# A change to a kernel

A Trainium2 kernel in Tile for eight cores. Each change is traced through the code before it is run; then its result is given, and at the end why.

## The inputs

From the reference program:

~~~python
D_MODEL = 2048
BATCH = 1
SEQ = 256
DEPTH = 1
GRID_W = 64
CTX_LEN = 256
HEAD_DIM = 128
N_Q_HEADS = 16
N_KV_HEADS = 4
Q_PER_KV = N_Q_HEADS // N_KV_HEADS
ATTN_WIDTH = N_Q_HEADS * HEAD_DIM
KV_WIDTH = N_KV_HEADS * HEAD_DIM
N_FOURIER_GROUPS = 4
FOURIER_GROUP_DIM = 256
FOURIER_WIDTH = N_FOURIER_GROUPS * FOURIER_GROUP_DIM
N_BRANCHES = 2
Q_END = ATTN_WIDTH
K_END = Q_END + KV_WIDTH
V_END = K_END + KV_WIDTH
F_END = V_END + FOURIER_WIDTH
IN_WIDTH = F_END + N_BRANCHES * D_MODEL
D_FF = 4 * D_MODEL
N_MOD = 6
Q_BLOCK = 128
ROPE_THETA = 10000.0
ROPE_AXIS_PAIRS = HEAD_DIM // 4
EPS = 1e-6
kernel_name = 'hybrid_gqa_fnet_adaln_prefix_block'
_drawn_inputs = setup_float32
def setup_float32(seed: int = 0) -> dict:
    key = jax.random.key(0)
    ks = jax.random.split(key, 17)
    def nrm(k, shape, scale):
        return jax.random.normal(k, shape, dtype=jnp.float32) * scale
    return {
        'x': nrm(ks[0], (BATCH, SEQ, D_MODEL), 1.0),
        'c': nrm(ks[1], (BATCH, D_MODEL), 1.0),
        'ctx': nrm(ks[2], (BATCH, CTX_LEN, D_MODEL), 1.0),
        'c_ctx': nrm(ks[3], (D_MODEL,), 1.0),
        'w_ada': nrm(ks[4], (DEPTH, D_MODEL, N_MOD * D_MODEL), 0.5 * D_MODEL ** -0.5),
        'b_ada': nrm(ks[5], (DEPTH, N_MOD * D_MODEL), 0.02),
        'norm1_g': 1.0 + nrm(ks[6], (DEPTH, D_MODEL), 0.02),
        'w_in': nrm(ks[7], (DEPTH, D_MODEL, IN_WIDTH), D_MODEL ** -0.5),
        'q_norm_g': 1.0 + nrm(ks[8], (DEPTH, HEAD_DIM), 0.02),
        'k_norm_g': 1.0 + nrm(ks[9], (DEPTH, HEAD_DIM), 0.02),
        'w_attn_o': nrm(ks[10], (DEPTH, ATTN_WIDTH, D_MODEL), ATTN_WIDTH ** -0.5),
        'w_fourier': nrm(ks[11], (DEPTH, FOURIER_WIDTH, D_MODEL), FOURIER_WIDTH ** -0.5),
        'w_out': nrm(ks[12], (DEPTH, D_MODEL, D_MODEL), D_MODEL ** -0.5),
        'norm2_g': 1.0 + nrm(ks[13], (DEPTH, D_MODEL), 0.02),
        'w1': nrm(ks[14], (DEPTH, D_MODEL, D_FF), D_MODEL ** -0.5),
        'w2': nrm(ks[15], (DEPTH, D_FF, D_MODEL), D_FF ** -0.5),
        'final_norm_g': 1.0 + nrm(ks[16], (D_MODEL,), 0.02),
    }
def setup_float32(seed=0):
    import zlib
    import numpy as np
    out = dict(_drawn_inputs(seed))
    spreads = {}
    factors = {'ctx': 6.324,
     'norm1_g': 8.0,
     'q_norm_g': 8.0,
     'k_norm_g': 8.0,
     'norm2_g': 5.904,
     'final_norm_g': 2.914}
    for name, (base, spread) in spreads.items():
        noise = np.random.default_rng([zlib.crc32(name.encode()), seed]).standard_normal(out[name].shape)
        drawn = base * np.exp(spread * noise) if base else spread * noise
        out[name] = jnp.asarray(drawn.astype(out[name].dtype))
    for name, factor in factors.items():
        out[name] = (out[name] * factor).astype(out[name].dtype)
    return out
def setup_inputs():
    return {k: jnp.asarray(v).astype(jnp.bfloat16) for k, v in setup_float32(0).items()}
~~~

## The kernel

This version passes the check below.

~~~python
import numpy as np
import concourse.bass as bass
from concourse import mybir
from concourse.libnrt import PhysicalAddress, get_dma_mask_from_physical, logical_to_physical_core_id
AX = ("core_a", "core_b", "hbm")
BF = mybir.dt.bfloat16
F16 = mybir.dt.float16
F32 = mybir.dt.float32
ACTF = mybir.ActivationFunctionType
OP = mybir.AluOpType
EPS = 1e-6
def input_shard_spec():
    return {
        "x": (None, None, AX),
        "ctx": (None, None, AX),
        "norm1_g": (None, AX),
        "norm2_g": (None, AX),
        "final_norm_g": (AX,),
        "w_attn_o": (None, None, AX),
        "w_fourier": (None, None, AX),
        "w_out": (None, None, AX),
        "w1": (None, None, AX),
        "w2": (None, AX, None),
    }
def _tables():
    p = np.arange(128)
    ident = np.eye(128)
    perm = np.zeros((128, 128))
    for i in range(64):
        perm[2 * i + 1, 2 * i] = -1.0
        perm[2 * i, 2 * i + 1] = 1.0
    inv = 1.0 / (10000.0 ** (np.arange(32) / 32.0))
    t = np.arange(256)
    ang = np.concatenate([(t // 64)[:, None] * inv, (t % 64)[:, None] * inv], axis=1)
    cos = np.repeat(np.cos(ang), 2, axis=1).T
    sin = np.repeat(np.sin(ang), 2, axis=1).T
    th = 2.0 * np.pi * ((t[:, None] * t[None, :]) % 256) / 256.0
    C, S = np.cos(th) / 16.0, np.sin(th) / 16.0
    seq = np.concatenate([C, S], axis=1)[0:128]
    a = np.concatenate([ident, perm], axis=1).astype(np.float16)
    ex = np.zeros((128, 2, 4))
    ex[:, 0] = [-0.5, 1.0, 0.0, 1.0]
    ex[:, 1] = [0.0, 0.0, 1.0, -1.0]
    b = np.concatenate([cos, sin], axis=1).astype(np.float16)
    return a, ex.reshape(128, 8).astype(np.float32), b, seq.astype(np.float16)
def _target(arm, r):
    ph = logical_to_physical_core_id(arm.logical - arm.logical % 8 + r, arm.node_id_4)
    pa = PhysicalAddress.from_phys(ph, node_id=arm.node_id_4)
    return dict(pid=pa.pnc, routing_id=pa.rid, dma_engine_mask=get_dma_mask_from_physical(int(arm) % 128, ph))
def kernel(tc, ins, outs):
    nc = tc.nc
    G = [list(range(8))]
    ET = mybir.EngineType
    SYNC = mybir.DependencyInfo(mybir.DependencyClass.Sync, mybir.DependencyReason.DATA)
    pid = nc.sync.partition_id()
    out = outs[0]
    ta, tex, tb, tseq = [nc.inline_tensor(t, name=f"tab{i}") for i, t in enumerate(_tables())]
    def kt(ap):
        return ap.rearrange("(t p) c -> p t c", p=128)
    def after(inst, *others):
        for o in others:
            tc.add_manual_dep(inst.ins, o.ins.name, SYNC, reason="pace")
        return inst
    with (
        tc.sbuf_pool(name="sb", bufs=1) as sb,
        tc.sbuf_pool(name="wk", bufs=2) as wk,
        tc.psum_pool(name="ps", bufs=8) as psp,
        tc.manual_schedule(engines={ET.PE, ET.SP, ET.Pool, ET.DVE, ET.Activation}),
    ):
        eps_t = sb.tile([128, 1], F32, name="eps_t")
        nc.vector.memset(eps_t[:], EPS)
        eps2k = sb.tile([128, 1], F32, name="eps2k")
        nc.vector.memset(eps2k[:], 2048 * EPS)
        one_t = sb.tile([128, 1], F32, name="one_t")
        nc.vector.memset(one_t[:], 1.0)
        ones = sb.tile([128, 128], BF, name="ones")
        nc.vector.memset(ones[:], 1.0 / 128)
        one8 = sb.tile([8, 128], BF, name="one8")
        nc.vector.memset(one8[:], 1.0)
        def power(dst, src, scale, ex, tmp, n=128):
            nc.scalar.activation(out=tmp, in_=src, func=ACTF.Ln, scale=scale, bias=eps_t[0:n])
            nc.scalar.activation(out=dst, in_=tmp, func=ACTF.Exp, scale=ex)
        def ps():
            return psp.tile([128, 512], F32, name="ps")
        mm = nc.tensor.matmul
        buf = lambda shape, dt, name, tag=None: sb.tile(shape, dt, name=name, **({"tag": tag} if tag else {}))
        xs = buf([128, 4, 256], BF, "xs")
        cst = buf([128, 256], F16, "cst")
        ident, perm = cst[:, 0:128], cst[:, 128:256]
        rows = buf([32, 128], BF, "rows")
        rowsn = buf([8, 128], BF, "rowsn")
        rows6 = buf([6, 256], BF, "rows6")
        r128 = lambda ap: ap.rearrange("(t p) -> t p", p=128)
        nc.scalar.dma_start(out=xs[:, 0:2, :], in_=kt(ins["x"][0]))
        nc.scalar.dma_start(out=xs[:, 2:4, :], in_=kt(ins["ctx"][0]))
        nc.scalar.dma_start(out=cst[:], in_=ta[:, :])
        nc.gpsimd.dma_start(out=rows[0:16], in_=r128(ins["c"][0]))
        nc.gpsimd.dma_start(out=rows[16:32], in_=r128(ins["c_ctx"]))
        nc.scalar.add_instruction(mybir.InstLoadActFuncSet(name=nc.get_next_instruction_name(), act_func_set_id=6, engine=ET.Activation))
        wada1 = buf([128, 16, 512], BF, "wada1", "tA")
        bada = ins["b_ada"][0].rearrange("(s d) -> s d", s=6)
        wada = ins["w_ada"][0].rearrange("k (s d) -> k s d", s=6)
        col = pid * 256
        def load_ada1(s, h, *dep):
            after(nc.sync.dma_start(
                out=wada1[:, 8 * h:8 * h + 8, 256 * s:256 * s + 256],
                in_=kt(wada[1024 * h:1024 * h + 1024, s, bass.ds(col, 256)]),
            ), *dep)
        parpe = nc.tensor.partition_id() % 2
        load_ada1(0, 0)
        nc.sync.dma_start(out=rows6[:], in_=bada[:, bass.ds(col, 256)])
        nc.sync.dma_start(out=rowsn[0:2], in_=r128(ins["norm1_g"][0]))
        load_ada1(0, 1)
        win = ins["w_in"][0]
        kv = pid // 2
        par = pid % 2
        ssq_o, ssq_a = buf([128, 4], F32, "ssq_o"), buf([128, 8, 4], F32, "ssq_a")
        hx_o, hx_a = buf([128, 2, 256], F16, "hx_o"), buf([128, 4096], F16, "hx_a")
        hc_o, hc_a = buf([128, 2, 256], F16, "hc_o"), buf([128, 4128], F16, "hc_a")
        hx_v, hc_v = (b[:, 0:4096].rearrange("p (r j f) -> p r j f", r=8, j=2) for b in (hx_a, hc_a))
        kv_o, kv_a = buf([128, 2, 256], F16, "kv_o"), buf([128, 2, 2, 256], F16, "kv_a")
        fp_o, fp_a = buf([128, 2, 256], F16, "fp_o"), buf([128, 2, 256], F16, "fp_a")
        f_o, f_a = buf([128, 256], F16, "f_o"), buf([128, 8, 256], F16, "f_a")
        o_o = [buf([128, 256], F16, f"o_o{j}") for j in range(2)]
        o_b = buf([128, 4096], F16, "o_b")
        o_a = [o_b[:, 2048 * j:2048 * j + 2048].rearrange("p (r f) -> p r f", r=8) for j in range(2)]
        m_o = [buf([128, 256], F16, f"m_o{j}") for j in range(2)]
        m_a = [buf([128, 8, 256], F16, f"m_a{j}") for j in range(2)]
        h2_o = [buf([128, 256], BF, f"h2_o{j}") for j in range(2)]
        h2_a = [o_b[:, 2048 * j:2048 * j + 2048].bitcast(BF).rearrange("p (r f) -> p r f", r=8) for j in range(2)]
        sq2_o, sq2_a = buf([1, 256], BF, "sq2_o"), buf([8, 256], BF, "sq2_a")
        pt_v = [hx_a[:, 2048 * t:2048 * t + 2048].bitcast(BF).rearrange("p (r f) -> p r f", r=8) for t in range(2)]
        fin_o = buf([128, 2, 258], BF, "fin_o")
        nc.vector.memset(fin_o[:], 0.0)
        nc.vector.memset(hc_a[:, 4096:4128], 0.0)
        fin_v = hc_a[:].bitcast(BF).rearrange("p (t r f) -> p t r f", r=8, t=2)
        shared = [ssq_a, hx_a, hc_a, kv_a, fp_a, f_a, o_b, *m_a, sq2_a]
        with tc.collective(replica_groups=G, shared_outs=[t[:] for t in shared], sems=22) as cc:
            sems = list(cc.sems)
            ap = lambda t: t if isinstance(t, bass.AP) else t[:]
            def gather(dst, src, pat, how="repeat"):
                sem = sems.pop(0)
                dst, src = ap(dst), ap(src)
                inc = cc.remote_dma_broadcast_einops(dst, src, remote_sem=sem, **{how: pat})
                cc.wait_inc(sem, inc, acquire=[dst])
            def pair(moves):
                sem = sems.pop(0)
                n = 0
                for arm in tc.SwitchCoreId([ET.Pool]):
                    r = arm.logical % 8
                    xfers = []
                    for dst, own, mate in moves(r % 2):
                        for src, to, half in ((mate, r ^ 1, 0x00FF), (own, r, 0xFF00)):
                            t = _target(arm, to)
                            xfers.append(bass.RemoteDMATransfer(
                                src=src, dsts=[bass.Dst(dst, rid=t["routing_id"], pnc=t["pid"], write_sem=sem.sem)],
                                dma_engine_mask=t["dma_engine_mask"] & half))
                    n = 8 * len(xfers)
                    cc.remote_dma_fused(xfers)
                cc.wait_inc(sem, n, acquire=[m[0] for c in range(2) for m in moves(c)])
            sq4 = []
            for t in range(4):
                junk = wk.tile([128, 256], BF, name="junk", tag="h256")
                if t < 2:
                    sq4.append(nc.scalar.activation(out=junk[:], in_=xs[:, t, :], func=ACTF.Square, accum_out=ssq_o[:, t:t + 1]))
                else:
                    sq4.append(nc.vector.tensor_tensor_reduce(out=junk[:], in0=xs[:, t, :], in1=xs[:, t, :], op0=OP.mult, op1=OP.add,
                                                              scale=1.0, scalar=0.0, accum_out=ssq_o[:, t:t + 1]))
            load_ada1(1, 0, *sq4)
            load_ada1(1, 1)
            wq = buf([128, 16, 256], BF, "wq", "tB")
            nc.sync.dma_start(out=rowsn[2:4], in_=r128(ins["norm2_g"][0]))
            nc.sync.dma_start(out=rowsn[4:6], in_=r128(ins["final_norm_g"]))
            nc.sync.dma_start(out=rowsn[6:7], in_=r128(ins["q_norm_g"][0]))
            nc.sync.dma_start(out=rowsn[7:8], in_=r128(ins["k_norm_g"][0]))
            wqs = win.rearrange("(r j p) c -> p r j c", j=2, p=128)
            wq4 = wq[:].rearrange("p (r j) c -> p r j c", j=2)
            nc.sync.dma_start(out=wq4[:, :, 0, :], in_=wqs[:, :, 0, bass.ds(col, 256)])
            nc.sync.dma_start(out=wq4[:, 0:4, 1, :], in_=wqs[:, 0:4, 1, bass.ds(col, 256)])
            rope = buf([128, 512], F16, "rope")
            nc.sync.dma_start(out=rope[:], in_=tb[:, :])
            kvx = buf([128, 4], F32, "kvx")
            nc.sync.dma_start(out=kvx[:], in_=tex[:, bass.ds(par * 4, 4)])
            gather(ssq_a, ssq_o, "R p f -> S p R f")
            rp = ps()
            mm(rp[:, 0:32], lhsT=rows[:], rhs=ident[0:32, 0:32], start=True, stop=True)
            vec = buf([128, 52], F32, "vec")
            nc.vector.tensor_copy(vec[:, 0:32], rp[:, 0:32])
            th = buf([128, 32], F32, "th")
            nc.scalar.activation(out=th[:], in_=vec[:, 0:32], func=ACTF.Exp, scale=-1.0)
            nc.vector.tensor_scalar(out=th[:], in0=th[:], scalar1=1.0, scalar2=None, op0=OP.add)
            nc.vector.reciprocal(out=th[:], in_=th[:])
            sil = buf([128, 16, 2], F16, "sil")
            for i in range(2):
                nc.vector.tensor_tensor(out=sil[:, :, i], in0=th[:, 16 * i:16 * i + 16], in1=vec[:, 16 * i:16 * i + 16], op=OP.mult)
            xT = buf([128, 2, 256], F32, "xT")
            xtp = ps()
            for j in range(2):
                for t in range(2):
                    mm(xtp[:, 256 * j + 128 * t:256 * j + 128 * t + 128], lhsT=xs[:, t, 128 * j:128 * j + 128], rhs=ident,
                       start=True, stop=True)
            mp = ps()
            def mod1_part(s, h):
                for i in (2 * s, 2 * s + 1):
                    for k in range(8 * h, 8 * h + 8):
                        mm(mp[:, 2 * i:2 * i + 2], lhsT=wada1[:, k, 128 * i:128 * i + 128], rhs=sil[:, k, :],
                           start=(i == 0 and k == 0), stop=(k == 15), skip_group_check=True)
            mod1_part(0, 0)
            rst = buf([128, 4], F32, "rst")
            nc.vector.tensor_reduce(out=rst[:], in_=ssq_a[:].rearrange("p r f -> p f r"), axis=mybir.AxisListType.X, op=OP.add)
            power(rst[:], rst[:], 1.0 / 2048, -0.5, rst[:])
            dg = buf([128, 4, 128], F16, "dg")
            for t in range(4):
                nc.vector.tensor_scalar(out=dg[:, t, :], in0=ident, scalar1=rst[:, t:t + 1], scalar2=None, op0=OP.mult)
            xh = [[ps() for _ in range(2)] for _ in range(2)]
            for s in range(2):
                for j in range(2):
                    for t in range(2):
                        mm(xh[s][j][:, 128 * t:128 * t + 128],
                           lhsT=xs[:, 2 * s + t, 128 * j:128 * j + 128], rhs=dg[:, 2 * s + t, :], start=True, stop=True)
            mod1_part(0, 1)
            rp2 = ps()
            mm(rp2[:, 0:2], lhsT=rowsn[0:2], rhs=ident[0:2, 0:2], start=True, stop=True)
            for j in range(2):
                mm(rp2[:, 16 + 6 * j:22 + 6 * j], lhsT=rows6[:, 128 * j:128 * j + 128], rhs=ident[0:6, 0:6], start=True, stop=True)
            nc.vector.tensor_copy(vec[:, 32:34], rp2[:, 0:2])
            nc.vector.tensor_copy(vec[:, 40:52], rp2[:, 16:28])
            n1g, n2g, fg = vec[:, 32:34], vec[:, 34:36], vec[:, 36:38]
            qg, kg = vec[:, 38:39], vec[:, 39:40]
            b_v = vec[:, 40:52].rearrange("p (j s) -> p s j", j=2)
            mod1_part(1, 0)
            mod1_part(1, 1)
            mod1 = buf([128, 4, 2], F32, "mod1")
            for i in range(2):
                nc.vector.tensor_tensor(out=mod1[:, :, i].rearrange("p (s j) -> p s j", s=2),
                                        in0=mp[:, 0:8].rearrange("p (s j b) -> p s j b", b=2, j=2)[:, :, :, i],
                                        in1=b_v[:, 0:2, :], op=OP.add)
            g1s = buf([128, 2, 2], F32, "g1s")
            for i in range(2):
                nc.vector.scalar_tensor_tensor(out=g1s[:, i, :], in0=mod1[:, 2:4, i], scalar=1.0, in1=n1g, op0=OP.add, op1=OP.mult)
            def modulated(s, ho, *dep):
                a = nc.vector.tensor_scalar(out=ho[:, 0, :], in0=xh[s][0][:, 0:256], scalar1=g1s[:, s, 0:1], scalar2=mod1[:, 0, s:s + 1],
                                            op0=OP.mult, op1=OP.add)
                b = nc.scalar.activation(out=ho[:, 1, :], in_=xh[s][1][:, 0:256], func=ACTF.Identity,
                                         scale=g1s[:, s, 1:2], bias=mod1[:, 1, s:s + 1])
                return [after(a, *dep), after(b, *dep)]
            hxdone = modulated(0, hx_o)
            for j in range(2):
                gather(hx_v[:, :, j, :], hx_o[:, j, :], "R p f -> S p R f")
            hx = lambda k: hx_v[:, k // 2, k % 2, :]
            hc = lambda k: hc_v[:, k // 2, k % 2, :]
            after(nc.sync.dma_start(out=wq4[:, 4:8, 1, :], in_=wqs[:, 4:8, 1, bass.ds(col, 256)]), *hxdone)
            wkvu = buf([128, 4096], BF, "wkvu", "tC")
            wkv = wkvu[:, 0:2048].rearrange("p (k c) -> p k c", k=16)
            wu = wkvu[:, 2048:4096].rearrange("p (k c) -> p k c", k=8)
            nc.sync.dma_start(out=wkv, in_=kt(win[:, bass.ds(par * 512 + kv * 128 + 2048, 128)]))
            nc.vector.tensor_copy(xT[:].rearrange("p a b -> p (a b)"), xtp[:])
            warm = ps()
            for _ in range(7):
                mm(warm[:], lhsT=ident, rhs=wq[:, 0:2, :].rearrange("p a b -> p (a b)"), start=True, stop=True)
            def norm_sq(p, n):
                sq = wk.tile([128, 512], BF, name="sq", tag="h512", bufs=6)
                nc.scalar.activation(out=sq[:, 0:n], in_=p, func=ACTF.Square)
                return sq
            def norm_rs(sq, n, ex=-0.5):
                sp = ps()
                mm(sp[:, 0:n], lhsT=ones[:], rhs=sq[:, 0:n], start=True, stop=True)
                rs = wk.tile([128, 512], F32, name="rs", tag="f512")
                power(rs[:, 0:n], sp[:, 0:n], 1.0, ex, rs[:, 0:n])
                return rs
            def norm_qn(p, rs, n):
                qn = wk.tile([128, 512], F16, name="qn", tag="h512", bufs=6)
                nc.vector.tensor_tensor(out=qn[:, 0:n], in0=p, in1=rs[:, 0:n], op=OP.mult)
                return qn
            def rope_mm(qn, n, gi):
                rp_ = ps()
                mm(rp_[:, 0:n], lhsT=pmg[:, gi, :], rhs=qn[:, 0:n], start=True, stop=True)
                return rp_
            def rope_vec(qn, rp_, a, gi, dst):
                t1 = wk.tile([128, 256], F16, name="t1", tag="t1", bufs=4)
                t2 = wk.tile([128, 256], F16, name="t2", tag="t1", bufs=4)
                nc.vector.tensor_tensor(out=t1[:], in0=qn[:, a:a + 256], in1=cosg[:, gi, :], op=OP.mult)
                nc.vector.tensor_tensor(out=t2[:], in0=rp_[:, a:a + 256], in1=tabs[gi][1][:, 256:512], op=OP.mult)
                nc.vector.tensor_tensor(out=dst, in0=t1[:], in1=t2[:], op=OP.add)
            qT = buf([128, 2, 256], F16, "qT")
            qp = ps()
            qmm = []
            for h in range(2):
                for j in range(2):
                    for k in range(h, 16, 2):
                        qmm.append(mm(qp[:, 256 * j:256 * j + 256], lhsT=wq[:, k, 128 * j:128 * j + 128], rhs=hx(k),
                                   start=(k == 0 and j == 0), stop=(k == 15), skip_group_check=True))
            hcdone = modulated(1, hc_o, qmm[0])
            for j in range(2):
                gather(hc_v[:, :, j, :], hc_o[:, j, :], "R p f -> S p R f")
            after(nc.sync.dma_start(out=wu, in_=wqs[:, :, par, bass.ds(kv * 256 + 3072, 256)]), *hcdone)
            dseq = buf([128, 2, 512], F16, "dseq")
            nc.sync.dma_start(out=dseq[:, 0, :], in_=tseq[:, :])
            q_sq = norm_sq(qp[:], 512)
            rp3 = ps()
            mm(rp3[:, 0:8], lhsT=rowsn[:], rhs=ident[0:8, 0:8], start=True, stop=True)
            nc.vector.tensor_copy(vec[:, 34:40], rp3[:, 2:8])
            cosg = buf([128, 2, 256], F16, "cosg")
            pmg = buf([128, 2, 128], F16, "pmg")
            kvg = buf([128, 1], F32, "kvg")
            nc.vector.scalar_tensor_tensor(out=kvg[:], in0=kg, scalar=kvx[:, 1:2], in1=kvx[:, 2:3], op0=OP.mult, op1=OP.add)
            ropekv = buf([128, 512], F16, "ropekv")
            nc.vector.tensor_scalar(out=ropekv[:, 0:256], in0=rope[:, 0:256], scalar1=kvx[:, 1:2], scalar2=kvx[:, 2:3], op0=OP.mult, op1=OP.add)
            nc.vector.tensor_scalar(out=ropekv[:, 256:512], in0=rope[:, 256:512], scalar1=kvx[:, 1:2], scalar2=None, op0=OP.mult)
            tabs = ((qg, rope), (kvg[:], ropekv))
            for i, (g, tab) in enumerate(tabs):
                sc = 1.0 if i else 128.0 ** -0.5
                nc.vector.tensor_scalar(out=cosg[:, i, :], in0=tab[:, 0:256], scalar1=g, scalar2=sc, op0=OP.mult, op1=OP.mult)
                nc.vector.tensor_scalar(out=pmg[:, i, :], in0=perm, scalar1=g, scalar2=sc, op0=OP.mult, op1=OP.mult)
            def kv_proj(src):
                p = ps()
                for k in (*range(0, 16, 2), *range(1, 16, 2)):
                    mm(p[:, 0:256], lhsT=wkv[:, k, :], rhs=src(k), start=(k == 0), stop=(k == 15))
                return p
            kp = kv_proj(hx)
            k_sq = norm_sq(kp[:, 0:256], 256)
            q_rs = norm_rs(q_sq, 512)
            q_qn = norm_qn(qp[:], q_rs, 512)
            kcp = kv_proj(hc)
            k_rs = norm_rs(k_sq, 256, kvx[:, 0:1])
            kc_sq = norm_sq(kcp[:, 0:256], 256)
            q_rp = rope_mm(q_qn, 512, 0)
            U = buf([128, 2, 256], F16, "U")
            up = ps()
            def u_part(t):
                for R in range(8):
                    mm(up[:, 256 * t:256 * t + 256], lhsT=hx_v[:, R, parpe, 128 * t:128 * t + 128], rhs=wu[:, R, :],
                       start=(R == 0), stop=(R == 7))
            u_part(0)
            rope_vec(q_qn, q_rp, 0, 0, qT[:, 0, :])
            k_qn = norm_qn(kp[:, 0:256], k_rs, 256)
            kc_rs = norm_rs(kc_sq, 256, kvx[:, 0:1])
            k_rp = rope_mm(k_qn, 256, 1)
            rope_vec(k_qn, k_rp, 0, 1, kv_o[:, 0, :])
            nc.vector.tensor_copy(dseq[:, 1, 0:512:2], dseq[:, 0, 0:512:2])
            u_part(1)
            kvdone = nc.vector.scalar_tensor_tensor(out=kv_o[:, 1, :], in0=kcp[:, 0:256], scalar=kvg[:], in1=kc_rs[:, 0:256],
                                                    op0=OP.mult, op1=OP.mult)
            pair(lambda c: [(kv_a[:, c, :, :], kv_o[:], kv_o[:])])
            kT = kv_a[:, 0, :, :].rearrange("p a b -> p (a b)")
            wg = buf([128, 16, 512], BF, "wg", "tD")
            def load_wg(i, h, *dep):
                after(nc.sync.dma_start(out=wg[:, 8 * h:8 * h + 8, 256 * i:256 * i + 256],
                                        in_=kt(win[1024 * h:1024 * h + 1024, bass.ds(col + 4096 + 2048 * i, 256)])), *dep)
            load_wg(0, 0)
            load_wg(0, 1)
            wf = buf([128, 8, 256], BF, "wf")
            nc.sync.dma_start(out=wf[:, 0:4, :], in_=kt(ins["w_fourier"][0, 0:512]))
            load_wg(1, 0, kvdone)
            load_wg(1, 1)
            nc.sync.dma_start(out=wf[:, 4:8, :], in_=kt(ins["w_fourier"][0, 512:1024]))
            wao = buf([128, 16, 256], BF, "wao", "tE")
            def load_wao(h, *dep):
                after(nc.sync.dma_start(out=wao[:, 8 * h:8 * h + 8, :], in_=kt(ins["w_attn_o"][0, 1024 * h:1024 * h + 1024])), *dep)
            load_wao(0)
            gt = buf([128, 2, 512], F32, "gt")
            gps = [None, None]
            def gate_part(i, h, js=(0, 1)):
                if gps[i] is None:
                    gps[i] = ps()
                for j in js:
                    for k in range(8 * h, 8 * h + 8):
                        mm(gps[i][:, 256 * j:256 * j + 256], lhsT=wg[:, k, 256 * i + 128 * j:256 * i + 128 * j + 128], rhs=hx(k),
                           start=(h == 0 and j == 0 and k == 0), stop=(k == 15), skip_group_check=True)
            def sigmoid(i):
                ge = gt[:, i, :]
                nc.vector.tensor_scalar(out=ge, in0=gps[i][:], scalar1=-80.0, scalar2=None, op0=OP.max)
                nc.scalar.activation(out=ge, in_=ge, func=ACTF.Exp, scale=-1.0)
                nc.scalar.activation(out=ge, in_=ge, func=ACTF.Ln, bias=one_t[:])
                nc.scalar.activation(out=ge, in_=ge, func=ACTF.Exp, scale=-1.0)
            nc.vector.tensor_scalar(out=dseq[:, 1, 1:512:2], in0=dseq[:, 0, 1:512:2], scalar1=-1.0, scalar2=None, op0=OP.mult)
            rope_vec(q_qn, q_rp, 256, 0, qT[:, 1, :])
            dneg = buf([128, 2, 256], F16, "dneg")
            nc.vector.tensor_scalar(out=dneg[:], in0=dseq[:, :, 256:512], scalar1=-1.0, scalar2=None, op0=OP.mult)
            nc.scalar.copy(out=U[:].rearrange("p a b -> p (a b)"), in_=up[:])
            gate_part(0, 0, (0,))
            ab = buf([128, 2, 512], F16, "ab")
            for b in range(2):
                abp = ps()
                for t in range(2):
                    mm(abp[:], lhsT=U[:, t, 128 * b:128 * b + 128], rhs=dseq[:, t, :], start=(t == 0), stop=(t == 1))
                nc.scalar.copy(out=ab[:, b, :], in_=abp[:])
            V = buf([128, 4, 128], F16, "V")
            P, mx, dgs, sps = {}, {}, {}, {}
            PT = [wk.tile([128, 4, 256], F16, name="PT") for _ in range(2)]
            for i in range(4):
                hd, t = i // 2, i % 2
                sps[i] = ps()
                mm(sps[i][:], lhsT=qT[:, hd, 128 * t:128 * t + 128], rhs=kT, start=True, stop=True)
                if i == 1:
                    vp = ps()
                    for k in range(4):
                        mm(vp[:, 128 * k:128 * k + 128], lhsT=kv_a[:, 1, k // 2, 128 * (k % 2):128 * (k % 2) + 128], rhs=ident,
                           start=True, stop=True)
            fpp = ps()
            for c in range(2):
                for b in range(2):
                    mm(fpp[:, 256 * c:256 * c + 256], lhsT=dseq[:, b, 128 * c:128 * c + 128], rhs=ab[:, b, 0:256], start=(b == 0), stop=False)
                    mm(fpp[:, 256 * c:256 * c + 256], lhsT=dneg[:, b, 128 * c:128 * c + 128], rhs=ab[:, b, 256:512], start=False, stop=(b == 1))
            for i in range(4):
                mx[i] = wk.tile([128, 4], F32, name="mx", tag="mx", bufs=4)
                nc.vector.reduce_max(out=mx[i][:, 0:1], in_=sps[i][:], axis=mybir.AxisListType.X, negate=True)
                P[i] = wk.tile([128, 512], F16, name="P", tag="P", bufs=4)
                nc.scalar.activation(out=P[i][:], in_=sps[i][:], func=ACTF.Exp, bias=mx[i][:, 0:1], accum_out=mx[i][:, 1:2])
            nc.scalar.copy(out=V[:].rearrange("p a b -> p (a b)"), in_=vp[:])
            def row_scale(i):
                nc.vector.reciprocal(out=mx[i][:, 2:3], in_=mx[i][:, 1:2])
                dgs[i] = wk.tile([128, 128], F16, name="dgs", tag="dgs", bufs=4)
                nc.vector.tensor_scalar(out=dgs[i][:], in0=ident, scalar1=mx[i][:, 2:3], scalar2=None, op0=OP.mult)
            fpdone = nc.vector.tensor_copy(fp_o[:].rearrange("p a b -> p (a b)"), fpp[:])
            pair(lambda c: [(fp_a[:, c, :], fp_o[:, c, :], fp_o[:, 1 - c, :])])
            load_wao(1, fpdone)
            for i in range(4):
                row_scale(i)
            gate_part(0, 0, (1,))
            gate_part(0, 1, (0,))
            for i in range(4):
                hd, t = i // 2, i % 2
                tp = ps()
                for k in range(4):
                    mm(tp[:, 128 * k:128 * k + 128], lhsT=P[i][:, 128 * k:128 * k + 128], rhs=dgs[i][:], start=True, stop=True)
                cp = nc.scalar.copy if t else nc.vector.tensor_copy
                cp(out=PT[hd][:, :, 128 * t:128 * t + 128], in_=tp[:].rearrange("p (a b) -> p a b", a=4))
            nc.vector.tensor_tensor(out=f_o[:], in0=fp_a[:, 0, :], in1=fp_a[:, 1, :], op=OP.add)
            gather(f_a, f_o, "R p f -> S p R f")
            for hd in range(2):
                op_ = ps()
                for k in range(4):
                    mm(op_[:, 0:256], lhsT=V[:, k, :], rhs=PT[hd][:, k, :], start=(k == 0), stop=(k == 3))
                odone = (nc.vector.tensor_copy if hd else nc.scalar.copy)(out=o_o[hd][:], in_=op_[:, 0:256])
                gather(o_a[hd], o_o[hd], "R p f -> S p R f")
            gate_part(0, 1, (1,))
            wout = buf([128, 16, 256], BF, "wout", "tF")
            after(nc.sync.dma_start(out=wout[:], in_=kt(ins["w_out"][0])), odone)
            wada2 = {}
            def load_ada(s, *dep):
                wada2[s] = buf([128, 16, 256], BF, f"wada2_{s}", f"tada{4 if s == 5 else s}")
                for h in range(2):
                    load_ada_half(s, h, *(dep if h == 0 else ()))
            def load_ada_part(s, a, b, *dep):
                after(nc.sync.dma_start(out=wada2[s][:, a:b, :], in_=kt(wada[128 * a:128 * b, s, bass.ds(col, 256)])), *dep)
            def load_ada_half(s, h, *dep):
                load_ada_part(s, 8 * h, 8 * h + 8, *dep)
            load_ada(2)
            sigmoid(0)
            gate_part(1, 0)
            gate_part(1, 1)
            sigmoid(1)
            w1t = {}
            w1 = lambda k, n: w1t[k % 2, k // 8][:, (k // 2) % 4, 128 * n:128 * n + 128]
            w1src = ins["w1"][0].rearrange("(r j p) c -> p j r c", j=2, p=128)
            def load_w1(j, h, *dep):
                if (j, h) == (0, 0):
                    w1t[0, 0] = buf([128, 4, 1024], BF, "w1a")[:]
                elif (j, h) == (0, 1):
                    t = buf([128, 8, 1024], BF, "w1b", "tD")
                    w1t[0, 1], w1t[1, 0] = t[:, 0:4, :], t[:, 4:8, :]
                elif (j, h) == (1, 1):
                    w1t[1, 1] = buf([128, 4, 1024], BF, "w1d", "tada2")[:]
                load_w1c(j, h, 0, *dep)
                if (j, h) != (0, 0):
                    load_w1c(j, h, 1)
            def load_w1r(j, r, h, *dep):
                c = slice(512 * h, 512 * h + 512)
                after(nc.sync.dma_start(out=w1t[j, r // 4][:, r % 4:r % 4 + 1, c], in_=w1src[:, j, r:r + 1, c]), *dep)
            def load_w1c(j, h, c, *dep):
                after(nc.sync.dma_start(out=w1t[j, h][:, 2 * c:2 * c + 2, :], in_=w1src[:, j, 4 * h + 2 * c:4 * h + 2 * c + 2, :]), *dep)
            mdone = []
            for j in range(2):
                pf, pa = ps(), ps()
                for k in range(8):
                    mm(pf[:, 0:256], lhsT=wf[:, k, 128 * j:128 * j + 128], rhs=f_a[:, k, :], start=(k == 0), stop=(k == 7))
                for hd in range(2):
                    for R in range(8):
                        mm(pa[:, 0:256], lhsT=wao[:, 2 * R + hd, 128 * j:128 * j + 128], rhs=o_a[hd][:, R, :],
                           start=(hd == 0 and R == 0), stop=(hd == 1 and R == 7))
                mf = wk.tile([128, 256], F32, name="mf", tag="f256", bufs=3)
                ma = wk.tile([128, 256], F32, name="ma", tag="f256", bufs=3)
                nc.vector.tensor_tensor(out=mf[:], in0=gt[:, 1, 256 * j:256 * j + 256], in1=pf[:, 0:256], op=OP.mult)
                nc.vector.tensor_tensor(out=ma[:], in0=gt[:, 0, 256 * j:256 * j + 256], in1=pa[:, 0:256], op=OP.mult)
                mdone.append(nc.vector.tensor_tensor(out=m_o[j][:], in0=ma[:], in1=mf[:], op=OP.add))
                gather(m_a[j], m_o[j], "R p f -> S p R f")
            for s in (4, 3):
                wada2[s] = buf([128, 16, 256], BF, f"wada2_{s}", f"tada{s}")
            for q in range(4):
                load_ada_part(4, 4 * q, 4 * q + 4, mdone[min(q, 1)])
            load_ada_half(3, 0)
            load_ada_half(3, 1)
            mod2 = buf([128, 6, 2], F32, "mod2")
            def mod_part(s):
                p = ps()
                for j in range(2):
                    for k in range(16):
                        mm(p[:, j:j + 1], lhsT=wada2[s][:, k, 128 * j:128 * j + 128], rhs=sil[:, k, 0:1],
                           start=(k == 0), stop=(k == 15))
                nc.vector.tensor_tensor(out=mod2[:, s, :], in0=p[:, 0:2], in1=b_v[:, s, :], op=OP.add)
            def keep_warm(n):
                p = ps()
                for _ in range(n):
                    mm(p[:, 0:256], lhsT=ident, rhs=cst[:], start=True, stop=True)
            x1 = buf([128, 2, 256], F32, "x1")
            yp = [ps() for _ in range(2)]
            mod_part(2)
            for h in range(2):
                for j in range(2):
                    for R in range(8):
                        mm(yp[j][:, 0:256], lhsT=wout[:, 2 * R + h, 128 * j:128 * j + 128], rhs=m_a[h][:, R, :],
                           start=(h == 0 and R == 0), stop=(h == 1 and R == 7))
            s2 = []
            for j in range(2):
                nc.vector.scalar_tensor_tensor(out=x1[:, j, :], in0=yp[j][:, 0:256], scalar=mod2[:, 2, j:j + 1], in1=xT[:, j, :],
                                               op0=OP.mult, op1=OP.add)
                s2.append(wk.tile([128, 256], BF, name="s2", tag="h256"))
                s2done = nc.scalar.activation(out=s2[j][:], in_=x1[:, j, :], func=ACTF.Square)
            sqp = ps()
            for j in range(2):
                mm(sqp[0:1, 0:256], lhsT=ones[:, 0:1], rhs=s2[j][:], start=(j == 0), stop=(j == 1))
            sqdone = nc.scalar.copy(out=sq2_o[:], in_=sqp[0:1, 0:256])
            load_w1(0, 0, sqdone)
            load_w1r(0, 2, 0)
            load_w1r(0, 2, 1)
            load_w1r(0, 3, 0)
            gather(sq2_a, sq2_o, "R p f -> S (R p) f")
            mod_part(4)
            g2s = buf([128, 2], F32, "g2s")
            nc.vector.scalar_tensor_tensor(out=g2s[:], in0=mod2[:, 4, :], scalar=1.0, in1=n2g, op0=OP.add, op1=OP.mult)
            fgd = buf([128, 2, 128], BF, "fgd")
            for j in range(2):
                nc.vector.tensor_scalar(out=fgd[:, j, :], in0=ident, scalar1=fg[:, j:j + 1], scalar2=None, op0=OP.mult)
            fgrow = buf([128, 256], F32, "fgrow")
            fgp = ps()
            for j in range(2):
                mm(fgp[:, 128 * j:128 * j + 128], lhsT=ones[:], rhs=fgd[:, j, :], start=True, stop=True)
            nc.vector.tensor_scalar(out=fgrow[:], in0=fgp[:, 0:256], scalar1=128.0 * 2048.0 ** 0.5, scalar2=None, op0=OP.mult)
            x1h = buf([128, 2, 256], F16, "x1h")
            nc.vector.tensor_copy(x1h[:], x1[:])
            nc.vector.memset(fin_v[:, :, :, 256:258], 0.0)
            stp = ps()
            mm(stp[:, 0:256], lhsT=one8[:], rhs=sq2_a[:], start=True, stop=True)
            mod_part(3)
            rv = wk.tile([128, 256], F32, name="rv", tag="f256", bufs=3)
            keep_warm(11)
            power(rv[:], stp[:, 0:256], 1.0 / 16, -0.5, rv[:])
            def send_h2(j, a, b):
                hg = wk.tile([128, 256], F32, name="hg", tag="f256", bufs=3)
                nc.vector.scalar_tensor_tensor(out=hg[:, a:b], in0=x1[:, j, a:b], scalar=g2s[:, j:j + 1], in1=rv[:, a:b], op0=OP.mult, op1=OP.mult)
                done = nc.vector.tensor_scalar(out=h2_o[j][:, a:b], in0=hg[:, a:b], scalar1=mod2[:, 3, j:j + 1], scalar2=None, op0=OP.add)
                gather(h2_a[j][:, :, a:b], h2_o[j][:, a:b], "R p f -> S p R f")
                return done
            h2done = send_h2(0, 0, 128)
            load_w1r(0, 3, 1, h2done)
            send_h2(0, 128, 256)
            send_h2(1, 0, 256)
            load_w1(0, 1)
            load_w1(1, 0)
            load_w1(1, 1)
            w2t = [buf([128, 8, 512], BF, "w2b", "tB")[:], buf([128, 8, 512], BF, "w2c", "tC")[:]]
            w2A = buf([128, 16, 512], BF, "w2a", "tA")
            w2t += [w2A[:, 0:8], w2A[:, 8:16]]
            w2 = lambda k, d: w2t[d // 512][:, k, d % 512:d % 512 + 128]
            for c in range(4):
                nc.sync.dma_start(out=w2t[c], in_=kt(ins["w2"][0, :, 512 * c:512 * c + 512]))
            load_ada(5)
            zp = [ps() for _ in range(4)]
            z = lambda n: zp[n // 2][:, 256 * (n % 2):256 * (n % 2) + 256]
            for c in range(4):
                for a, b in ((0, 128), (128, 256)) if c == 0 else ((0, 256),):
                    for n in range(8):
                        for R in (2 * c, 2 * c + 1):
                            mm(z(n)[:, a:b], lhsT=w1(2 * R, n), rhs=h2_a[0][:, R, a:b],
                               start=(R == 0 and n % 2 == 0 and a == 0), stop=False, skip_group_check=True)
            act = buf([128, 8, 256], BF, "act")
            for c in range(3):
                for n in range(8):
                    for R in (2 * c, 2 * c + 1):
                        mm(z(n), lhsT=w1(2 * R + 1, n), rhs=h2_a[1][:, R, :], start=False, stop=False, skip_group_check=True)
            for n in range(8):
                for R in (6, 7):
                    mm(z(n), lhsT=w1(2 * R + 1, n), rhs=h2_a[1][:, R, :], start=False, stop=(R == 7), skip_group_check=True)
                if n % 2:
                    q = n // 2
                    zr = wk.tile([128, 512], F32, name="zr", tag="f512")
                    nc.scalar.activation(out=zr[:], in_=zp[q][:], func=ACTF.Relu)
                    nc.vector.tensor_tensor(out=act[:, 2 * q:2 * q + 2, :].rearrange("p a b -> p (a b)"), in0=zr[:], in1=zr[:], op=OP.mult)
            g2d = buf([128, 2, 128], F16, "g2d")
            pt_o = [buf([128, 8, 256], BF, f"pt_o{t}", "tE" if t else "tada3") for t in range(2)]
            ot = [buf([128, 8, 256], BF, f"ot{t}", "tF" if t else "tada2") for t in range(2)]
            tok = lambda t: slice(128 * t, 128 * t + 128)
            def product_part(p, t, S, ks):
                for j in range(2):
                    for k in ks:
                        mm(p[:, 128 * j:128 * j + 128], lhsT=w2(k, 256 * S + 128 * j), rhs=act[:, k, tok(t)],
                           start=(j == 0 and k == 0), stop=(k == 7), skip_group_check=True)
            def product_out(p, t, S):
                (nc.scalar.copy if S % 2 else nc.vector.tensor_copy)(out=pt_o[t][:, S, :], in_=p[:, 0:256])
            def product(t, S):
                p = ps()
                product_part(p, t, S, range(8))
                product_out(p, t, S)
            fin_sem = [sems.pop(0) for _ in range(3)]
            def finish(t):
                for j in range(2):
                    p = ps()
                    c = slice(128 * j, 128 * j + 128)
                    mm(p[:, 0:128], lhsT=x1h[:, j, tok(t)], rhs=ident, start=True, stop=False)
                    for R in range(8):
                        mm(p[:, 0:128], lhsT=pt_v[t][:, R, c], rhs=g2d[:, j, :], start=False, stop=(R == 7))
                    junk = wk.tile([128, 256], BF, name="junk2", tag="h256")
                    with nc.allow_low_precision(reason="the sum is rounded once, when it is stored"):
                        nc.scalar.activation(out=junk[:, 0:128], in_=p[:, 0:128], func=ACTF.Square, accum_out=fin_o[:, t, 256 + j:257 + j])
                    nc.vector.tensor_tensor(out=fin_o[:, t, c], in0=p[:, 0:128], in1=fgrow[:, c], op=OP.mult)
                    if t == 1 or j == 1:
                        send_fin(t, slice(128 * j if t else 0, 258 if j else 128), j == 1)
            def send_fin(t, c, last):
                for arm in tc.SwitchCoreId([ET.Pool]):
                    r = arm.logical % 8
                    to = _target(arm, 0)
                    assert to["dma_engine_mask"].bit_count() == (16 if r < 4 else 8)
                    cc.remote_dma(fin_v[:, t, r, c], fin_o[:, t, c], remote_sem=fin_sem[t], local_sem=fin_sem[2], **to)
                    n = to["dma_engine_mask"].bit_count()
                    if t == 1 and last:
                        cc.wait_inc(fin_sem[2], 3 * n, acquire_for_writing=[fin_o[:]], block_collective=True)
                    if r == 0 and last:
                        cc.wait_inc(fin_sem[t], 96 * (1 + t), acquire=[fin_v[:, t, :, :]])
            def inv_rms(t):
                fs = wk.tile([128, 1], F32, name="fs", tag="fs")
                nc.vector.tensor_reduce(out=fs[:], in_=fin_v[:, t, :, 256:258], axis=mybir.AxisListType.XY, op=OP.add)
                nc.scalar.activation(out=fs[:], in_=fs[:], func=ACTF.Ln, bias=eps2k[:])
                nc.scalar.activation(out=fs[:], in_=fs[:], func=ACTF.Exp, scale=-0.5)
                return fs
            def store(t, fs, a, b, on):
                o, v = ot[t][:, a:b, :], fin_v[:, t, a:b, 0:256]
                if on == "v":
                    nc.vector.tensor_scalar(out=o, in0=v, scalar1=fs[:], scalar2=None, op0=OP.mult)
                else:
                    nc.scalar.activation(out=o, in_=v, func=ACTF.Identity, scale=fs[:])
                nc.sync.dma_start(out=out[0, tok(t), 256 * a:256 * b], in_=o.rearrange("p r f -> p (r f)"))
            def half_product(S, j):
                c = slice(128 * j, 128 * j + 128)
                p = ps()
                for k in range(8):
                    mm(p[:, 0:128], lhsT=w2(k, 256 * S + 128 * j), rhs=act[:, k, tok(1)], start=(k == 0), stop=(k == 7))
                (nc.scalar.copy if S % 2 else nc.vector.tensor_copy)(out=pt_o[1][:, S, c], in_=p[:, 0:128])
            def send_half(j):
                c = slice(128 * j, 128 * j + 128)
                gather(pt_v[1][:, :, c], pt_o[1][:, :, c], "R p S f -> S p R f", how="rearrange")
            first = [ps() for _ in range(4)]
            for ks in (range(0, 4), range(4, 6), range(6, 8)):
                for S in range(4):
                    product_part(first[S], 0, S, ks)
            for S in range(4):
                product_out(first[S], 0, S)
            for S in range(4):
                half_product(S, 0)
            product(0, 4)
            product(0, 5)
            half_product(4, 0)
            half_product(5, 0)
            product(0, 6)
            product(0, 7)
            gather(pt_v[0], pt_o[0], "R p S f -> S p R f", how="rearrange")
            half_product(6, 0)
            half_product(7, 0)
            send_half(0)
            mod_part(5)
            for j in range(2):
                nc.vector.tensor_scalar(out=g2d[:, j, :], in0=ident, scalar1=mod2[:, 5, j:j + 1], scalar2=None, op0=OP.mult)
            for S in range(8):
                half_product(S, 1)
            send_half(1)
            finish(0)
            finish(1)
            fs0 = inv_rms(0)
            store(0, fs0, 0, 2, "v")
            store(0, fs0, 2, 3, "s")
            store(0, fs0, 3, 5, "v")
            fs1 = inv_rms(1)
            store(0, fs0, 5, 8, "v")
            store(1, fs1, 0, 2, "v")
            store(1, fs1, 2, 4, "s")
            store(1, fs1, 4, 8, "v")
~~~

## The check

Each version is built for the chip and then run in the instruction-level simulator with its race detector on. The run must end, and the outputs must be finite and agree with the reference within bounds. A version can fail by a data race, a semaphore race, a deadlock, NaN or inf, wrong values, a read of memory that it has not written, or a refusal by the build. The simulator fills memory that was never written with NaN and refuses most reads of bytes that still belong to an earlier tile. Tile gives a tile its slot at its first write; tiles of one tag take their slots in the order in which the code first writes them, while other ready work may be reordered; a deadlock over slots is found when the kernel is built.

## Change 1, to the kernel above

~~~diff
--- before.py
+++ after.py
@@ -116,8 +116,8 @@
         par = pid % 2
         ssq_o, ssq_a = buf([128, 4], F32, "ssq_o"), buf([128, 8, 4], F32, "ssq_a")
         hx_o, hx_a = buf([128, 2, 256], F16, "hx_o"), buf([128, 4096], F16, "hx_a")
-        hc_o, hc_a = buf([128, 2, 256], F16, "hc_o"), buf([128, 4128], F16, "hc_a")
-        hx_v, hc_v = (b[:, 0:4096].rearrange("p (r j f) -> p r j f", r=8, j=2) for b in (hx_a, hc_a))
+        hc_o, hc_a = buf([128, 2, 256], F16, "hc_o"), buf([128, 4096], F16, "hc_a")
+        hx_v, hc_v = (b[:].rearrange("p (r j f) -> p r j f", r=8, j=2) for b in (hx_a, hc_a))
         kv_o, kv_a = buf([128, 2, 256], F16, "kv_o"), buf([128, 2, 2, 256], F16, "kv_a")
         fp_o, fp_a = buf([128, 2, 256], F16, "fp_o"), buf([128, 2, 256], F16, "fp_a")
         f_o, f_a = buf([128, 256], F16, "f_o"), buf([128, 8, 256], F16, "f_a")
@@ -130,12 +130,11 @@
         h2_a = [o_b[:, 2048 * j:2048 * j + 2048].bitcast(BF).rearrange("p (r f) -> p r f", r=8) for j in range(2)]
         sq2_o, sq2_a = buf([1, 256], BF, "sq2_o"), buf([8, 256], BF, "sq2_a")
         pt_v = [hx_a[:, 2048 * t:2048 * t + 2048].bitcast(BF).rearrange("p (r f) -> p r f", r=8) for t in range(2)]
-        fin_o = buf([128, 2, 258], BF, "fin_o")
-        nc.vector.memset(fin_o[:], 0.0)
-        nc.vector.memset(hc_a[:, 4096:4128], 0.0)
+        fin_o = buf([128, 2, 256], BF, "fin_o")
+        fsq_o, fsq_a = buf([128, 2, 2], F32, "fsq_o"), buf([128, 2, 8, 2], F32, "fsq_a")
         fin_v = hc_a[:].bitcast(BF).rearrange("p (t r f) -> p t r f", r=8, t=2)
-        shared = [ssq_a, hx_a, hc_a, kv_a, fp_a, f_a, o_b, *m_a, sq2_a]
-        with tc.collective(replica_groups=G, shared_outs=[t[:] for t in shared], sems=22) as cc:
+        shared = [ssq_a, hx_a, hc_a, kv_a, fp_a, f_a, o_b, *m_a, sq2_a, fsq_a]
+        with tc.collective(replica_groups=G, shared_outs=[t[:] for t in shared], sems=26) as cc:
             sems = list(cc.sems)
             ap = lambda t: t if isinstance(t, bass.AP) else t[:]
             def gather(dst, src, pat, how="repeat"):
@@ -539,7 +538,6 @@
             nc.vector.tensor_scalar(out=fgrow[:], in0=fgp[:, 0:256], scalar1=128.0 * 2048.0 ** 0.5, scalar2=None, op0=OP.mult)
             x1h = buf([128, 2, 256], F16, "x1h")
             nc.vector.tensor_copy(x1h[:], x1[:])
-            nc.vector.memset(fin_v[:, :, :, 256:258], 0.0)
             stp = ps()
             mm(stp[:, 0:256], lhsT=one8[:], rhs=sq2_a[:], start=True, stop=True)
             mod_part(3)
@@ -602,7 +600,9 @@
                 p = ps()
                 product_part(p, t, S, range(8))
                 product_out(p, t, S)
-            fin_sem = [sems.pop(0) for _ in range(3)]
+            fsq_sem = [sems.pop(0) for _ in range(2)]
+            fin_sem = [[sems.pop(0) for _ in range(2)] for _ in range(2)]
+            fin_done = sems.pop(0)
             def finish(t):
                 for j in range(2):
                     p = ps()
@@ -611,35 +611,35 @@
                     for R in range(8):
                         mm(p[:, 0:128], lhsT=pt_v[t][:, R, c], rhs=g2d[:, j, :], start=False, stop=(R == 7))
                     junk = wk.tile([128, 256], BF, name="junk2", tag="h256")
-                    with nc.allow_low_precision(reason="the sum is rounded once, when it is stored"):
-                        nc.scalar.activation(out=junk[:, 0:128], in_=p[:, 0:128], func=ACTF.Square, accum_out=fin_o[:, t, 256 + j:257 + j])
+                    nc.scalar.activation(out=junk[:, 0:128], in_=p[:, 0:128], func=ACTF.Square, accum_out=fsq_o[:, t, j:j + 1])
                     nc.vector.tensor_tensor(out=fin_o[:, t, c], in0=p[:, 0:128], in1=fgrow[:, c], op=OP.mult)
-                    if t == 1 or j == 1:
-                        send_fin(t, slice(128 * j if t else 0, 258 if j else 128), j == 1)
-            def send_fin(t, c, last):
+                    send_fin(t, j)
+            def send_fin(t, j):
+                c = slice(128 * j, 128 * j + 128)
                 for arm in tc.SwitchCoreId([ET.Pool]):
                     r = arm.logical % 8
                     to = _target(arm, 0)
-                    assert to["dma_engine_mask"].bit_count() == (16 if r < 4 else 8)
-                    cc.remote_dma(fin_v[:, t, r, c], fin_o[:, t, c], remote_sem=fin_sem[t], local_sem=fin_sem[2], **to)
                     n = to["dma_engine_mask"].bit_count()
-                    if t == 1 and last:
-                        cc.wait_inc(fin_sem[2], 3 * n, acquire_for_writing=[fin_o[:]], block_collective=True)
-                    if r == 0 and last:
-                        cc.wait_inc(fin_sem[t], 96 * (1 + t), acquire=[fin_v[:, t, :, :]])
+                    assert n == (16 if r < 4 else 8)
+                    if j == 1:
+                        cc.remote_dma(fsq_a[:, t, r, :], fsq_o[:, t, :], remote_sem=fsq_sem[t], local_sem=fin_done, **to)
+                    cc.remote_dma(fin_v[:, t, r, c], fin_o[:, t, c], remote_sem=fin_sem[t][r // 2 % 2], local_sem=fin_done, **to)
+                    if (t, j) == (1, 1):
+                        cc.wait_inc(fin_done, 6 * n, acquire_for_writing=[fin_o[:], fsq_o[:]], block_collective=True)
+                    if r == 0 and j == 1:
+                        cc.wait_inc(fsq_sem[t], 96, acquire=[fsq_a[:, t, :, :]])
+                        for g in range(2):
+                            cc.wait_inc(fin_sem[t][g], 96, acquire=[fin_v[:, t, 2 * g:2 * g + 2, :], fin_v[:, t, 2 * g + 4:2 * g + 6, :]])
             def inv_rms(t):
                 fs = wk.tile([128, 1], F32, name="fs", tag="fs")
-                nc.vector.tensor_reduce(out=fs[:], in_=fin_v[:, t, :, 256:258], axis=mybir.AxisListType.XY, op=OP.add)
+                nc.vector.tensor_reduce(out=fs[:], in_=fsq_a[:, t, :, :], axis=mybir.AxisListType.XY, op=OP.add)
                 nc.scalar.activation(out=fs[:], in_=fs[:], func=ACTF.Ln, bias=eps2k[:])
                 nc.scalar.activation(out=fs[:], in_=fs[:], func=ACTF.Exp, scale=-0.5)
                 return fs
-            def store(t, fs, a, b, on):
-                o, v = ot[t][:, a:b, :], fin_v[:, t, a:b, 0:256]
-                if on == "v":
-                    nc.vector.tensor_scalar(out=o, in0=v, scalar1=fs[:], scalar2=None, op0=OP.mult)
-                else:
-                    nc.scalar.activation(out=o, in_=v, func=ACTF.Identity, scale=fs[:])
-                nc.sync.dma_start(out=out[0, tok(t), 256 * a:256 * b], in_=o.rearrange("p r f -> p (r f)"))
+            def store(t, fs, a):
+                o, v = ot[t][:, a:a + 2, :], fin_v[:, t, a:a + 2, :]
+                nc.vector.tensor_scalar(out=o, in0=v, scalar1=fs[:], scalar2=None, op0=OP.mult)
+                nc.sync.dma_start(out=out[0, tok(t), 256 * a:256 * a + 512], in_=o.rearrange("p r f -> p (r f)"))
             def half_product(S, j):
                 c = slice(128 * j, 128 * j + 128)
                 p = ps()
@@ -676,11 +676,10 @@
             finish(0)
             finish(1)
             fs0 = inv_rms(0)
-            store(0, fs0, 0, 2, "v")
-            store(0, fs0, 2, 3, "s")
-            store(0, fs0, 3, 5, "v")
+            store(0, fs0, 0)
+            store(0, fs0, 4)
             fs1 = inv_rms(1)
-            store(0, fs0, 5, 8, "v")
-            store(1, fs1, 0, 2, "v")
-            store(1, fs1, 2, 4, "s")
-            store(1, fs1, 4, 8, "v")
+            store(0, fs0, 2)
+            store(0, fs0, 6)
+            for a in (0, 4, 2, 6):
+                store(1, fs1, a)
~~~

### Trace

1. The diff, in order.
 - `hc_a` shrinks from 4128 to 4096 F16 columns. `hx_v` and `hc_v` now view the whole of each buffer.
 - `fin_o` goes from 258 to 256 columns per t. Its memset and the memset of `hc_a[:, 4096:4128]` go. `fsq_o` [128,2,2] and `fsq_a` [128,2,8,2], both F32, are new. `fsq_a` joins `shared`, and `sems` goes from 22 to 26.
 - The memset of `fin_v[:, :, :, 256:258]` goes.
 - Three final semaphores become seven: `fsq_sem` (2), `fin_sem` (2 by 2) and `fin_done`.
 - `finish` sums squares into `fsq_o`. `send_fin` sends each half and, at j == 1, the sums. Core 0 waits per t on the sums and on two groups of cores.
 - `inv_rms` reduces `fsq_a`. `store` always takes two ranks and always uses VectorE. The order of the stores changes.

2. Shapes of the views. `hc_a` has 4096 two-byte elements. `hc_v` needs 8 x 2 x 256 = 4096. `fin_v` under `bitcast(BF)` needs 2 x 8 x 256 = 4096. Both fit exactly, so `fin_v[:, t, r, c]` with c up to 256 stays inside the buffer. Per partition, growth is 16 bytes for `fsq_o` and 128 for `fsq_a`, less 64 and 8 saved, before padding. Space is not the concern.

3. Does the semaphore list run out? Pops through `gather`: ssq 1, hx 2, hc 2, f 1, o 2, m 2, sq2 1, h2 3 (from three `send_h2` calls), pt 1 + 2 = 17. `pair` takes 2, making 19. The old three made 22. The new seven make 26, which equals `sems=26`.

4. Are the counts on core 0 right? The assert gives n = 16 for r < 4 and 8 otherwise, and the passing code's 96 for one transfer from each core is 4 x 16 + 4 x 8.
 - `fsq_sem[t]` gets one transfer from each of eight cores: 96, as waited.
 - `fin_sem[t][r // 2 % 2]`: r = 0, 1, 4, 5 map to group 0, and r = 2, 3, 6, 7 to group 1. One group gets 2 x 16 + 2 x 8 = 48 per half, and 96 over j = 0 and 1.
 - The acquired ranges are `2 * g:2 * g + 2` and `2 * g + 4:2 * g + 6`. For g = 0 these are ranks 0–1 and 4–5, and for g = 1 ranks 2–3 and 6–7.
 Each wait asks for the entire count its semaphore can ever receive, so no partial mixture of senders meets it.

5. Local completion. For t = 0 a core issues one transfer at j = 0 and two at j = 1, and the same for t = 1. That is six transfers, and `fin_done` is awaited once at `6 * n`. Several transfers in flight share this semaphore, which is the hazard that the DMA page of the Trainium skill describes for intermediate counts. Here only the final total is awaited, so it closes.

6. Could the remote writes land on data still in use? `fin_v` overlays `hc_a`, whose readers are the matmuls of `kv_proj(hc)`. A core reaches `finish` only after the pt gather brings a product from every core. Core 0's products come later on its PE queue than `kv_proj(hc)`, and matmuls complete in program order by the TensorE page of the Trainium skill. `fsq_a` has a separate slot per (t, r) and no earlier user.

7. Are the sent bytes written? `accum_out=fsq_o[:, t, j:j + 1]` runs for j = 0 and 1 before the sums are sent at j == 1. `fin_o[:, t, c]` is written by the multiply before each `send_fin(t, j)`. Dropping the memset of `fin_o` leaves no unwritten byte in a sent range. The accumulator output into a buffer without a memset matches `ssq_o` and `mx`, and fp32 output removes the need for the low-precision permission.

8. Who writes `fsq_a` before it is read, on each core? The only writer is `cc.remote_dma(fsq_a[:, t, r, :], ...)`, and its target is `to = _target(arm, 0)`. All eight senders therefore write core 0's copy. On core 0, slots r = 0..7 for t = 0 and 1 are all filled, and the waits under `if r == 0 and j == 1` order the read.
 What of core 1? Its arm of the switch issues the sends and, at (1, 1), waits for `fin_done`. It receives nothing in `fsq_a`. No memset names `fsq_a`, and no local instruction writes it.

9. Does core 1 execute the read? `fs0 = inv_rms(0)` is traced at the top level, outside every `SwitchCoreId` arm. Its first instruction, `nc.vector.tensor_reduce(... in_=fsq_a[:, t, :, :] ...)`, is thus issued on every core. On cores 1 to 7 it reads 8 x 2 fp32 words per partition that nothing has written. The simulator fills such memory with NaN. The reduction gives NaN, `Ln` and `Exp` carry it on, and `store` multiplies it into `ot` and sends it to `out`.

10. Did the removed lines cover this case? The old sums lived in `fin_v[:, t, :, 256:258]`, which was zeroed on every core by `nc.vector.memset(fin_v[:, :, :, 256:258], 0.0)`, after an earlier memset of the tail past 4096. On cores 1 to 7 the old reduction gave zero, and `bias=eps2k[:]` kept the logarithm finite. That protection left with the memsets and nothing replaces it for `fsq_a`. Listing `fsq_a` in `shared_outs` is not a visible write. What the builder does with that list beyond sharing is not printed.

11. Do the ordinary columns of `fin_v` share the fault? On cores 1 to 7, `hc_a[:, 0:4096]` was filled by the two hc gathers, which broadcast from every core to every core. `store` there reads old but written fp16 bits viewed as bf16, as in the passing version. Only the sums are unwritten.

12. The stores. `a` = 0, 4, 2, 6, each two ranks wide, covers 0..8 once for both t. The DRAM slice `256 * a:256 * a + 512` matches [128, 512]. The VectorE operands are SBUF bf16 with an fp32 per-partition scalar, which is legal. Core 0 waits for both groups in the Pool arm before its stores.

13. Weighing. Counts, semaphores, views, space and core 0's data path all hold. The finding is that `inv_rms` on cores 1 to 7 reads `fsq_a`, never written there. It holds on every schedule, since no instruction on those cores ever writes those bytes. NaN follows directly, so the failure may also be reported as NaN, but the read of unwritten memory comes first. The forecast is a failure by that read, unless the unprinted collective setup fills `fsq_a`.

Verdict before the run: it reads memory that it has not written, or goes out of bounds (chance of passing: 10 in 100).

### Result

The version read memory that it had not written, or went out of bounds.

~~~text
concourse.bass_interp.WorkerFailure: Worker process crashed during simulation: 2 (exit code 1), 3 (exit code 1), 4 (exit code 1), 5 (exit code 1), 6 (exit code 1), 7 (exit code 1), 8 (exit code 1)
Worker 2 raised RuntimeError: Attempt to read data for sbuf tensor fsq_a_160 (id: 42) accessed memory that's uninitialized
(The other workers' errors are in this exception's `raised`, and on stderr.)
~~~

## Trying a fix

Steps 8 to 10 of the trace found this fault. Workers 2 to 8 are the seven cores other than core 0, worker 1, which is absent from the list; the message quotes worker 2. Its `fsq_a_160` is `fsq_a`, read by the `tensor_reduce` of `inv_rms`.

~~~diff
--- before.py
+++ after.py
@@ -133,4 +133,5 @@
         fin_o = buf([128, 2, 256], BF, "fin_o")
         fsq_o, fsq_a = buf([128, 2, 2], F32, "fsq_o"), buf([128, 2, 8, 2], F32, "fsq_a")
+        nc.vector.memset(fsq_a[:], 0.0)
         fin_v = hc_a[:].bitcast(BF).rearrange("p (t r f) -> p t r f", r=8, t=2)
         shared = [ssq_a, hx_a, hc_a, kv_a, fp_a, f_a, o_b, *m_a, sq2_a, fsq_a]
~~~

Every core now writes all of `fsq_a` before the collective opens, where the passing version cleared the tail of `hc_a`, so cores 1 to 7 reduce zeros and `eps2k` keeps `Ln` finite. No space or semaphore is added. The new risk is the peers' writes on core 0 racing with the memset, but many gathers lie between. A second fault in the split waits could still have been hidden; that weighs little. Chance of passing: 88 in 100.

The patched version passed the check.

The run confirms that the memset removes the unwritten read on cores 1 to 7 and that no second fault showed in the simulator; the patched version was not run on a chip. It cures the fault at one printed place, and every new semaphore and split send of the change stays. That workers 2 to 8 are the cores other than core 0 is an inference: the message prints worker numbers without mapping them to cores.

## Why change 1 failed

The deciding rule, that a version can fail by a read of bytes of its core's memory which nothing, local or remote, has written, comes from the check. Neither `shared_outs` nor `cc.wait_inc` writes bytes. Before the change, `nc.vector.memset(fin_v[:, :, :, 256:258], 0.0)` protected the reduction. The new zeros define the bytes on cores 1 to 7 without making those results meaningful, since their `fin_v` holds old `hc_a` bits in the passing kernel too; core 0's received data is complete without them.

The trace in hindsight. The outcome and its cause were reached: steps 8 and 9 decided it, and step 10 named the lost memset.

Step 12 is false: "Core 0 waits for both groups in the Pool arm before its stores." Those `cc.wait_inc` calls execute nothing in the arm; each later read waits only for the counts that acquire its ranks, so `store(0, fs0, 0)`, reading ranks 0 and 1, depends on only group 0 of the two, besides the sums behind `fs0`.

Step 10 left open what the builder does with `shared_outs`; the result settles that it did not fill `fsq_a` there. Step 13's alternative report of NaN did not occur, nor did the chain of NaN into `out` in step 9: the run stopped at the read itself.

To carry over. When a change moves received data to a new buffer that only one core is sent, but the code reading it runs on every core, check that on each other core something, such as a local memset or a remote write, has written those bytes before that read, or that only the receiving core executes the read.
